# A change to a kernel

A Trainium2 kernel in raw Bass. Each change is traced through the code before it is run; then its result is given, and at the end why.

## The inputs

From the reference program:

~~~python
D_MODEL = 1024
BATCH = 1
SEQ = 128
DEPTH = 4
DEC_BATCH = 1
DEC_SEQ = 256
PAST_LEN = 128
GRID_W = 64
N_MIXERS = 3
N_A = (DEPTH + 2) // 3
N_B = (DEPTH + 1) // 3
N_C = DEPTH // 3
N_MOD = 9
D_FF = ((8 * D_MODEL // 3 + 127) // 128) * 128
EPS = 1e-6
H_A = D_MODEL // 128
DK_A = 128
DV_A = 128
INNER_A = H_A * DV_A
CONV_K = 5
CHUNK = 64
H_B = D_MODEL // 128
DH_B = 64
Q_BLOCK = 128
ROPE_BASE = 10000.0
POOL_WINDOWS = (2, 4, 8, 16)
POOL_GW = D_MODEL // 4
kernel_name = 'hybrid_diffusion_prefix_trunk_step'
F32 = jnp.float32
_drawn_inputs = setup_inputs
def setup_inputs(seed: int = 0) -> dict:
    key = jax.random.key(seed)
    ks = iter(jax.random.split(key, 40))
    D = D_MODEL
    def nrm(shape, s=1.0):
        return jax.random.normal(next(ks), shape, F32) * s
    inp = {}
    inp['x_prompt'] = nrm((BATCH, SEQ, D))
    inp['x_sample'] = nrm((DEC_BATCH, DEC_SEQ, D))
    inp['state_a'] = nrm((DEC_BATCH, N_A, 2, H_A, DK_A, DV_A), 0.1)
    inp['cache_k'] = nrm((DEC_BATCH, N_B, PAST_LEN, H_B, 2 * DH_B))
    inp['cache_v'] = nrm((DEC_BATCH, N_B, PAST_LEN, H_B, 2 * DH_B))
    inp['c'] = nrm((DEC_BATCH, D))
    inp['c_ctx'] = nrm((D,))
    inp['w_mod'] = nrm((DEPTH, D, N_MOD * D), 0.5 * D ** -0.5)
    inp['b_mod'] = nrm((DEPTH, N_MOD * D), 0.01)
    inp['norm_g'] = 1.0 + nrm((DEPTH, 3, D), 0.02)
    inp['ffn_wg'] = nrm((DEPTH, 2, D, D_FF), D ** -0.5)
    inp['ffn_wu'] = nrm((DEPTH, 2, D, D_FF), D ** -0.5)
    inp['ffn_wd'] = nrm((DEPTH, 2, D_FF, D), D_FF ** -0.5)
    inp['a_w_in'] = nrm((N_A, D, 4 * INNER_A + 4 * H_A), D ** -0.5)
    inp['a_conv'] = nrm((N_A, CONV_K, 3 * INNER_A), CONV_K ** -0.5)
    a_val = jax.random.uniform(next(ks), (N_A, 2, H_A), F32, minval=1.0, maxval=16.0)
    inp['a_A_log'] = jnp.log(a_val)
    dt = jnp.exp(jax.random.uniform(next(ks), (N_A, 2, H_A), F32,
                                    minval=math.log(1e-3), maxval=math.log(1e-1)))
    inp['a_dt_bias'] = dt + jnp.log(-jnp.expm1(-dt))
    inp['a_norm_g'] = 1.0 + nrm((N_A, DV_A), 0.02)
    inp['a_w_out'] = nrm((N_A, INNER_A, D), INNER_A ** -0.5)
    inp['b_w_qkv'] = nrm((N_B, D, 3 * H_B * 2 * DH_B), D ** -0.5)
    inp['b_lam'] = nrm((N_B, 4, DH_B), 0.1)
    inp['b_norm_g'] = 1.0 + nrm((N_B, 2 * DH_B), 0.02)
    inp['b_w_out'] = nrm((N_B, H_B * 2 * DH_B, D), (H_B * 2 * DH_B) ** -0.5)
    inp['c_w_pool'] = nrm((N_C, 4, POOL_GW, POOL_GW), POOL_GW ** -0.5)
    inp['c_scale'] = 1.0 + nrm((N_C, D), 0.02)
    inp['final_g'] = 1.0 + nrm((D,), 0.02)
    return inp
def setup_inputs(seed=0):
    import zlib
    import numpy as np
    out = dict(_drawn_inputs(seed))
    spreads = {}
    factors = {'a_norm_g': 8.0, 'b_norm_g': 92.78, 'c_scale': 138.377, 'final_g': 21.105}
    for name, (base, spread) in spreads.items():
        noise = np.random.default_rng([zlib.crc32(name.encode()), seed]).standard_normal(out[name].shape)
        drawn = base * np.exp(spread * noise) if base else spread * noise
        out[name] = __import__('jax').numpy.asarray(drawn.astype(out[name].dtype))
    for name, factor in factors.items():
        out[name] = (out[name] * factor).astype(out[name].dtype)
    return out
~~~

## The kernel

This version passes the check below. Parts that the changes do not touch are left out, as marked.

~~~python
import math
import numpy as np
import concourse.bass as bass
from concourse import mybir
from concourse.alu_op_type import AluOpType as ALU
F32 = mybir.dt.float32
F32R = mybir.dt.float32r
BF16 = mybir.dt.bfloat16
ACT = mybir.ActivationFunctionType
AX = mybir.AxisListType
P = 128
D = 1024
KT = D // P
DEPTH = 4
TP, TS = 128, 256
T = TP + TS
TC = T + 2
NT = T // P
D_FF = 2816
FT = D_FF // P
N_MOD = 9
# ... lines 22 to 26 left out
CHANNEL_SPANS = ((0, TP), (TP, T))
PART = KT * P
POOL_WINDOWS = (2, 4, 8, 16)
GROUP = 4
# ... lines 31 to 33 left out
BLK = 16
AB = 4 * HEADS
MOD_TILES = 2
MOD_UNITS = N_MOD * KT // MOD_TILES
MOD_PROLOGUE = 3 * KT // MOD_TILES
MOD_PER_FFN = 18
# ... lines 40 to 50 left out
ROW_A_LOG, ROW_DT, ROW_LAM, ROWS = 0, 32, 64, 64 + 4 * DH
CONV_PAD = CONV // 2
CONV_W = CONV_PAD + TP + CONV_PAD + TS + CONV_PAD
# ... lines 54 to 62 stand in the diff
AT_NEG_MAX, AT_SUM, AT_RECIP, AT_SCALED, AT_LAM, AT_NEG_LAM, AT_NORM = 16, 24, 32, 40, 44, 46, 47
def weight_phases():
    mixers = (("a_in", 11, 3), ("a_out", 3, 2)), (("b_in", 8, 3), ("b_out", 3, 2)), (("c_in", 1, 2),)
    out = []
    for layer in range(DEPTH):
        out.append(("ffn", FT, 3, 2 * layer))
# ... lines 69 to 73 left out
        self.name, self.units, self.last_parts, self.index = name, units, last_parts, index
# ... lines 75 to 77 left out
class Unit:
    def __init__(self, phase, k, body=0):
        n = phase.n0 + k
        self.phase, self.k = phase, k
        self.n = n + 2 * body
        self.slot = n % 2
        self.landed = 16 * (n // 2 + body + 1)
        self.local = k + 2 * body
        self.parts_before = phase.parts0 + 3 * (k + 2 * body)
        last = k == phase.units - 1
        self.parts = phase.last_parts if last else 3
        self.first_two = isinstance(self.n, int) and self.n < 2
    def split_count(self, q):
        return self.parts_before + q + 1
    def width(self, q):
        return KT * AB if self.phase.name == "a_in" and self.k == self.phase.units - 1 and q == 2 else PART
def build(nc, inp, out, stages=3 * DEPTH):
    phases = []
    for name, units, last, index in weight_phases():
# ... lines 97 to 101 left out
    for ph in phases:
        by_stage.setdefault(stage_of(ph), []).append(ph)
    def phase_of(n):
        return next(ph for ph in phases if ph.n0 <= n < ph.n0 + ph.units)
    def following(unit):
        n = unit.n + 1
        if n >= phases[-1].n0 + phases[-1].units:
            return None
        nxt = phase_of(n)
        return Unit(nxt, n - nxt.n0)
# ... lines 112 to 128 left out
        layer = (f + 1) // 2
# ... lines 130 to 142 left out
    def oT_base(layer):
        return KT * layer
# ... lines 145 to 148 left out
    def place(name, shape, dtype=F32, at=None):
        size = int(np.prod(shape[1:])) * 4
        if at is None:
            at = top[0]
            top[0] += size + (-size) % 32
        assert at + size <= nc.sbuf_usable_end, (name, at + size, nc.sbuf_usable_end)
        return nc.alloc_sbuf_tensor_at(name, shape, dtype, offset=at)
    region_raw = top[0]
    raw = place("raw", [P, 2, 3, PART])
    region_m = top[0]
# ... lines 159 to 163 left out
    xT_hi, xT_lo = xS_hi[:, :, 0:T], xS_lo[:, :, 0:T]
# ... lines 165 to 172 left out
    modv = place("modv", [P, 2, N_MOD * KT, 2])
    scale_col = place("scale_col", [P, KT, 2])
# ... lines 175 to 181 left out
    at_small = place("at_small", [P, 64])
# ... lines 183 to 187 left out
    region_r = top[0]
    KB = 1024
    scratch = place("scratch", [P, 4, SCRATCH_W], at=region_r + 48 * KB)
# ... lines 191 to 195 left out
    xhat = place("xhat", [P, NT, D], at=region_r + 24 * KB)
# ... lines 197 to 200 left out
    final_row = place("final_row", [P, D], at=region_r)
# ... lines 202 to 230 left out
    at_v = place("at_v", [P, NT, D], at=region_r + 24 * KB)
    past_k = place("past_k", [P, D], at=region_r + 36 * KB)
    past_v = place("past_v", [P, D], at=region_r + 40 * KB)
    at_o = place("at_o", [P, NT, HEADS, P], at=region_r)
    rope_a = place("rope_a", [P, D], at=region_r + 44 * KB)
    rope_b = place("rope_b", [P, D], at=region_r + 48 * KB)
    qT = place("qT", [P, HEADS, T], at=region_w)
# ... lines 238 to 246 stand in the diff
    BANK_RSTD, BANK_MOD = 4, 5
    def turned(k, c):
        if c:
            return ps[k // 2][:, k % 2 * TS:k % 2 * TS + TS]
        return ps[6 + k // 4][:, k % 4 * TP:k % 4 * TP + TP]
    PROJ_BANK = (6, 7, 5)
    sem = nc.alloc_semaphore
# ... lines 254 to 264 left out
    scale_ready, diag_ready = sem("scale_ready"), sem("diag_ready")
    gate_mm, gate_ready = sem("gate_mm"), sem("gate_ready")
    res_prod, res_pool, res_dve = sem("res_prod"), sem("res_pool"), sem("res_dve")
    sumsq_ready, rstd_ready, xhat_ready = sem("sumsq_ready"), sem("rstd_ready"), sem("xhat_ready")
    sub_done, first_tap = sem("sub_done"), sem("first_tap")
    tr_ready, xn_ready, xT_ready = sem("tr_ready"), sem("xn_ready"), sem("xT_ready")
# ... lines 271 to 277 left out
    otr_ready, on_ready, ohi_ready, oT_ready = sem("otr_ready"), sem("on_ready"), sem("ohi_ready"), sem("oT_ready")
# ... lines 279 to 292 left out
    qkv_copied, past_in, roped, lam_ready, lam_exp = (sem(s) for s in ("qkv_copied", "past_in", "roped", "lam_ready", "lam_exp"))
    cache_out = sem("cache_out")
# ... lines 295 to 301 stand in the diff
    def vec_of(r):
        return r // 3 % 2, 3 * KT * (r % 3)
    def xn_base(r):
        return KT * tail_index(r // 3)
    def added(r, t):
        return (res_pool, 4 * r + 2 * t + 2) if t < NT - 1 else (res_dve, 2 * r + 2)
    def mod_needed(r):
        layer, which = divmod(r, 3)
# ... lines 310 to 314 left out
    def mod_count(m, i=0):
        if isinstance(m, int) and m <= MOD_PROLOGUE and not (m == MOD_PROLOGUE and i):
            return mod_first_sum, 4 * sum(u < m for u in MOD_ON_DVE) + i
        return mod_sum, 4 * (m - MOD_PROLOGUE) + i
    def mod_column(layer, unit, t, c):
        return modv[:, layer % 2, bass.ds(MOD_TILES * unit + t, 1), c:c + 1].rearrange("p t c -> p (t c)")
    def mod_unit(eng, weights, landed, count, m, layer, unit):
        eng.wait_ge(landed, count)
        for i, (t, c) in enumerate(((0, 0), (1, 0), (0, 1), (1, 1))):
            if not (isinstance(m, int) and m == 0 and i == 0):
                eng.wait_ge(*mod_count(m, i))
            eng.scalar_tensor_tensor(mod_junk[:], weights[:, t], 1.0, cond[:, c], ALU.mult, ALU.mult,
                                     accum_out=mod_column(layer, unit, t, c)).then_inc(mod_count(m, 1)[0], 1)
# ... lines 328 to 332 left out
    class Steps:
        def __init__(self, eng, s):
            self.eng, self.s, self.n = eng, s, 0
        def settle(self, ins):
            self.n += 1
            ins.then_inc(self.s, 1)
            self.eng.wait_ge(self.s, self.n)
    CHUNK_OF = ((0, 0), (1, 2), (2, 1))
# ... lines 341 to 369 left out
    SM_X, SM_G, SM_GC, SM_TOTAL, SM_EG, SM_GLAST, SM_EKD, SM_NBEG, SM_BETA, SM_B, SM_ABS, SM_NSP = range(12)
# ... lines 371 to 390 left out
    def _(sp):
        def load_unit(unit):
# ... lines 393 to 401 left out
            dst = raw[:, unit.slot].rearrange("p q c -> p (q c)")[:, 0:width]
# ... lines 403 to 414 left out
            sp.dma_start(dst, src).then_inc(raw_landed[unit.slot], 16)
        def load_mod(m, slot, layer, unit):
            sp.wait_ge(*mod_count(m - 1))
            src = inp["mod_w"][layer, bass.ds(unit, 1)].rearrange("u p c -> (u p) c")
            sp.dma_start(mod_raw[:, slot].rearrange("p t c -> p (t c)"), src).then_inc(mod_landed[slot], 16)
        sp.dma_start(cond[:].rearrange("p c k -> p (c k)"), inp["cond"].to_broadcast([P, 2 * D])).then_inc(cond_in, 16)
        sp.dma_start(cond_cols, inp["cond_cols"]).then_inc(cond_in, 16)
        for m in range(MOD_PROLOGUE):
            dst, landed, _ = mod_operand(m)
            src = inp["mod_rows"][MOD_ON_PE.index(m)] if m in MOD_ON_PE else inp["mod_w"][0, m]
            sp.dma_start(dst.rearrange("p t c -> p (t c)"), src).then_inc(landed, 16)
            if m >= MOD_PROLOGUE - 2:
                load_unit(Unit(phases[0], m - MOD_PROLOGUE + 2))
        for stage in range(NORMS):
            for ph in by_stage[stage]:
# ... lines 430 to 435 stand in the diff
                                    sp.wait_ge(w_dve[2 * d + quad], event("dve", 2 * d + quad, 0, 2, "o"))
                        if last:
                            load_unit(Unit(ph, ph.units - 2))
                            load_unit(Unit(ph, ph.units - 1))
                        for u in range(2):
                            if not (ph.n0 == 0 and first) and not last:
                                load_unit(Unit(ph, u, 0 if first else b))
                            for step, m, slot, _, layer in mod_steps(f, b, first, last):
                                if step == u:
                                    load_mod(m, slot, layer, m - MOD_UNITS * layer)
                            if f == 0 and last and u == 0 and stages > 1:
                                load_unit(Unit(by_stage[1][0], 0))
                        for step, m, slot, _, layer in mod_steps(f, b, first, last):
                            if step == 2:
                                load_mod(m, slot, layer, m - MOD_UNITS * layer)
                    bodies(sp, FT // 2, load_body)
                elif ph.name == "a_out":
                    a = ph.index // 3
                    for quad in range(2):
                        hs = heads_of(quad)
                        for d in range(2):
                            j = 2 * d + quad
                            sp.wait_ge(w_act[j], event("act", j, a, 0, "st"))
                            sp.dma_start(out["state"][a, d, hs].rearrange("h k v -> k h v"), state[:, d, hs]).then_inc(state_stored, 16)
                    sp.wait_ge(state_stored, 16 * (4 * a + 4))
                    for d in range(2):
                        sp.dma_start(state[:, d], inp["state_a"][a, d].rearrange("h k v -> k h v")).then_inc(state_in, 16)
                    for j in range(4):
                        sp.wait_ge(w_mm[j], event("mm", j, a, 2, "vn"))
# ... lines 465 to 483 left out
    def _(pool):
        steps = Steps(pool, pool_seq)
        pool.dma_start(cols[:], inp["cols"]).then_inc(consts_in, 16)
        pool.dma_start(ident[:], inp["ident"]).then_inc(consts_in, 16)
# ... lines 488 to 490 left out
        pool.dma_start(tri[:], inp["tri"]).then_inc(consts_in, 16)
        pool.dma_start(rope_tab[:], inp["rope_tab"]).then_inc(consts_in, 16)
        pool.dma_start(rows[:], inp["rows"].to_broadcast([P, ROWS])).then_inc(consts_in, 16)
# ... lines 494 to 503 left out
        def residual(r):
            for t in range(NT - 1):
                for half in range(2):
                    span = slice(512 * half, 512 * half + 512)
                    pool.wait_ge(res_prod, 6 * r + 2 * t + half + 1)
                    pool.tensor_tensor(x[:, t, span], x[:, t, span], xhat[:, t, span], ALU.add).then_inc(res_pool, 1)
            for t in range(NT):
                norm_root(r + 1, t)
        def mixer_root():
# ... lines 513 to 524 stand in the diff
            pool.wait_ge(qkv_copied, 8 * NT)
            pool.dma_start(out["cache_k"], at_k[:, 0]).then_inc(cache_out, 16)
            pool.dma_start(out["cache_v"], at_v[:, 0]).then_inc(cache_out, 16)
        def delta_net(layer):
            a = layer // 3
            pool.wait_ge(xT_ready, xT_base(3 * layer + 1) + KT)
            pool.memset(scratch[:, 0:2], 0.0).then_inc(pad_zero, 1)
            pool.wait_ge(*mod_count(MOD_UNITS * (DEPTH if a else 1)))
            pool.dma_start(dn_const[:], inp["dn_const"]).then_inc(mask_in, 16)
# ... lines 534 to 539 left out
            for e, (c, quad) in enumerate(MAP_ORDER[:4]):
                for d in range(2):
# ... lines 542 to 546 left out
                    for b in range(4):
                        rows_of = slice(32 * b, 32 * b + 32)
# ... lines 549 to 580 left out
            for w in range(1, WAVES):
# ... lines 582 to 593 left out
                for j in range(4):
# ... lines 595 to 600 left out
                    else:
# ... lines 602 to 604 left out
                        pool.tensor_tensor(W_O[2][j], W_O[2][j], dn_o[:, CHUNK_OF[2][d], heads_of(quad)], ALU.add).then_inc(w_pool[j], 1)
                if w == 1:
                    spread_next(1)
            for n, j in enumerate(OUT_ORDER):
# ... lines 609 to 611 left out
                root(slice(at, at + GROUP), P, o_root)
        for r in range(NORMS):
            kind = ("ffn", "abca"[r // 3], "ffn")[r % 3]
# ... lines 615 to 622 stand in the diff
                attention(r // 3)
# ... lines 624 to 630 stand in the diff
            dst = out["y_prompt"] if t == 0 else out["y_sample"][(t - 1) * P:t * P]
            pool.dma_start(dst, xhat[:, t]).then_inc(stored, 16)
    @block.scalar
    def _(act):
        steps = Steps(act, act_seq)
        def round_part(unit, q):
            if q >= unit.parts:
                return
            if q == 0:
                act.wait_ge(raw_landed[unit.slot], unit.landed)
            if not unit.first_two:
                which, count = release(unit, q)
                act.wait_ge(part_done[which], count)
            w = unit.width(q)
            act.activation(split_hi[:, unit.slot, q, 0:w], raw[:, unit.slot, q, 0:w], ACT.Copy).then_inc(hi_ready, 1)
        def round_unit(unit):
            for q in range(3):
                round_part(unit, q)
# ... lines 649 to 657 left out
        act.wait_ge(*mod_count(6))
# ... lines 659 to 661 left out
        def gate_rows(r, rows=range(4), banks=range(4)):
            for i, bank in zip(rows, banks):
                act.wait_ge(gate_mm, 4 * r + i + 1)
                act.activation(gate_bc[:, i // 2, (i % 2) * 512:(i % 2) * 512 + 512], ps[bank][:], ACT.Copy).then_inc(gate_ready, 1)
        def square(r, t):
            act.wait_ge(*added(r - 1, t))
            act.activation(xhat[:, t], x[:, t], ACT.Square, accum_out=sumsq[:, t:t + 1]).then_inc(sumsq_ready, 1)
        def ffn_norm(r, f):
            if r:
                square(r, 0)
            act.wait_ge(scale_ready, r + 1)
            for c, (lo, hi) in enumerate(CHANNEL_SPANS):
                for k in range(KT):
# ... lines 675 to 678 left out
                    ins = act.activation(xT_hi[:, k, lo:hi], turned(k, c), ACT.Copy, scale=scale_col[:, k, c:c + 1])
                    if c == 0 and k % 4 == 3:
                        ins.then_inc(hi_first, 1)
                    if c and k % 2:
                        ins.then_inc(hi_rest, 1)
            if r:
# ... lines 685 to 710 stand in the diff
            def body(b, first, last):
                for u in range(2):
                    k = u if first else ph.units - 2 + u if last else u
                    unit = Unit(ph, k, 0 if first or last else b)
                    nxt = following(unit) if (last and u == 1) else Unit(ph, k + 1, 0 if first or last else b)
                    j = unit.local
                    par = u % 2
# ... lines 718 to 720 left out
                    if first and u == 0:
                        act.wait_ge(rstd_mm, f + 1)
                        act.activation(rstd_bc[:, 0:T], ps[BANK_RSTD][:, 0:T], ACT.Copy).then_inc(rstd_copied, 1)
# ... lines 724 to 732 left out
                    act.activation(hid_hi[:, par], hidden[:, par], ACT.Copy).then_inc(hid_hi_done, 1)
# ... lines 734 to 740 left out
        def proj_a(ph):
            a = ph.index // 3
            def copy_padded(i, w, unit, q):
# ... lines 744 to 746 left out
                for c, (lo, hi) in enumerate(CHANNEL_SPANS):
                    pad = CONV_PAD * (c + 1)
# ... lines 749 to 757 left out
            def silu(i, w):
                act.wait_ge(conv_step, CONV_STEPS * (24 * a + i + 1))
                for c, (lo, hi) in enumerate(CHANNEL_SPANS):
                    pad = 2 * CONV_PAD * c // 2
                    dst = qkvz[:, bass.ds(i, 1), lo:hi].rearrange("p o c -> p (o c)")
                    ins = act.activation(dst, scratch[:, 2 + w % 2, lo + pad:hi + pad], ACT.Silu)
                ins.then_inc(conv_silu, 1)
            def body(b, first):
                for u in range(2):
                    unit = Unit(ph, u, 0 if first else b)
                    nxt = Unit(ph, u + 1, 0 if first else b)
# ... lines 769 to 873 left out
        def tail(layer, kind, out_ph):
# ... lines 875 to 891 left out
            nxt = following(Unit(out_ph, out_ph.units - 1))
            if nxt:
                round_unit(nxt)
        def attention(ph):
# ... lines 896 to 899 left out
            for k in range(ph.units):
                unit = Unit(ph, k)
                for t in range(NT):
# ... lines 903 to 905 left out
                    lo, end = 3 * P * k, 3 * P * (k + 1)
# ... lines 907 to 913 left out
            for h in range(HEADS):
                act.wait_ge(head_tr, 2 * h + 1)
                act.activation(qT[:, h], ps[h % 2][:, 0:T], ACT.Copy, scale=DH ** -0.5).then_inc(q_head, 1)
            items = NT * HEADS
            for i in range(items + 2):
                if i < items:
                    par, slot, keys = i % 2, i % PROBS, P if i % NT == 0 else T
# ... lines 921 to 928 left out
                if i >= 2:
                    j = i - 2
                    par, keys = j % 2, P if j % NT == 0 else T
# ... lines 932 to 934 left out
                    act.activation(probT[:, par, 0:keys], ps[4 * par + 2][:, 0:keys], ACT.Copy).then_inc(pT_copied, 1)
            act.wait_ge(ao_done, items)
            act.wait_ge(ao_copied, items)
# ... lines 938 to 948 stand in the diff
            if kind == "f":
# ... lines 950 to 956 stand in the diff
                tail(r // 3, "a", phs[1])
            if kind == "b":
                attention(phs[0])
                tail(r // 3, "b", phs[1])
            if kind == "c":
                pooling(phs[0])
        norm(NORMS)
    @block.vector
    def _(dve):
        steps = Steps(dve, dve_seq)
        def rest_part(unit, q):
            if q >= unit.parts:
                return
            w = unit.width(q)
            dve.wait_ge(hi_ready, unit.split_count(q))
            dve.tensor_tensor(split_lo[:, unit.slot, q, 0:w], raw[:, unit.slot, q, 0:w],
                              f32(split_hi[:, unit.slot, q, 0:w]), ALU.subtract).then_inc(lo_ready, 1)
        def rest_unit(unit):
            for q in range(3):
                rest_part(unit, q)
        def vectors(r):
            par, v0 = vec_of(r)
            dve.wait_ge(*mod_count(mod_needed(r)))
# ... lines 980 to 983 left out
        def gates(r):
# ... lines 985 to 987 left out
            par, v0 = vec_of(r)
# ... lines 989 to 1002 left out
        def scales(r):
            par, v0 = vec_of(r)
# ... lines 1005 to 1007 left out
        def normalised_rows(r):
            for t in range(NT):
                dve.wait_ge(rstd_ready, NT * r + t + 1)
                dve.tensor_scalar(xhat[:, t], x[:, t], rstd[:, t:t + 1], None, ALU.mult).then_inc(xhat_ready, 1)
        def ffn_norm(r, f):
            par, v0 = vec_of(r)
# ... lines 1014 to 1017 left out
            for c, (lo, hi) in enumerate(CHANNEL_SPANS):
# ... lines 1019 to 1025 left out
                for k in range(KT):
# ... lines 1027 to 1032 left out
                    ins = dve.scalar_tensor_tensor(xT_lo[:, k, lo:hi], turned(k, c), scale_col[:, k, c:c + 1],
                                                   f32(xT_hi[:, k, lo:hi]), ALU.mult, ALU.subtract)
                    if c:
                        ins.then_inc(xT_ready, 1)
            if r == 0 or by_stage[r - 1][0].name == "ffn":
                rest_part(unit, 2)
            for t in range(NT):
                dve.wait_ge(rstd_ready, NT * r + t + 1)
# ... lines 1041 to 1051 stand in the diff
                steps.settle(dve.tensor_copy(xT_hi[:, k], row))
                dve.tensor_tensor(xT_lo[:, k], row, f32(xT_hi[:, k]), ALU.subtract).then_inc(xT_ready, 1)
        def ffn(ph, r):
            f = ph.index
            s0 = FT * f
            def body(b, first, last):
                if last and r + 1 < NORMS:
                    gates(r + 1)
                for u in range(2):
# ... lines 1061 to 1063 left out
                    nxt = following(unit) if (last and u == 1) else Unit(ph, k + 1, body_of)
                    j = unit.local
                    par = u % 2
# ... lines 1067 to 1072 left out
                    dve.tensor_tensor(gate_n[:, par], ps[BANK_GATE][:, 0:TC], rstd_bc[:], ALU.mult).then_inc(gate_norm, 1)
# ... lines 1074 to 1076 left out
                    dve.tensor_tensor(up_n[:, par], ps[BANK_UP][:, 0:TC], rstd_bc[:], ALU.mult).then_inc(up_norm, 1)
# ... lines 1078 to 1106 left out
        def proj_a(ph):
            a = ph.index // 3
            def convolve(i, w):
                dve.wait_ge(first_tap, 24 * a + i + 1)
                for tap in range(1, CONV):
                    weight = cols[:, bass.ds(COL_CONV + 24 * CONV * a + CONV * i + tap, 1)]
                    for part, (lo, hi) in enumerate(CONV_PARTS):
                        src, dst = scratch[:, w % 2, lo + tap:hi + tap], scratch[:, 2 + w % 2, lo:hi]
# ... lines 1115 to 1286 left out
        def tail(layer, kind, out_ph):
# ... lines 1288 to 1313 left out
            nxt = following(Unit(out_ph, out_ph.units - 1))
            if nxt:
                rest_unit(nxt)
        def attention(ph):
# ... lines 1318 to 1335 left out
            for i in range(items + 3):
                if i < items:
                    par, slot, keys = i % 2, i % PROBS, P if i % NT == 0 else T
# ... lines 1339 to 1343 left out
                if 1 <= i <= items:
# ... lines 1345 to 1353 left out
                    dve.scalar_tensor_tensor(p0, p1, second, p0, ALU.mult, ALU.add).then_inc(prob_done, 1)
# ... lines 1355 to 1358 left out
        def rotate():
            dve.wait_ge(qkv_copied, 6 * NT)
            groups = D // DH
            for t in range(1, NT):
                cos = rope_tab[:, t - 1, 0:1].to_broadcast([P, groups, DH])
                sin = rope_tab[:, t - 1, 1].rearrange("p (o b i f) -> p o b i f", o=1, b=2, i=2)
                for v in (at_q, at_k):
# ... lines 1366 to 1369 left out
                    for i in range(2):
                        s4 = sin[:, :, :, i].to_broadcast([P, groups, 2, DH // 4])
                        ins = dve.tensor_tensor(r4[:, :, :, i], x4[:, :, :, 1 - i], s4, ALU.mult)
                    steps.settle(ins)
                    dve.tensor_tensor(v[:, t], rope_a[:], rope_b[:], ALU.add).then_inc(roped, 1)
# ... lines 1375 to 1406 stand in the diff
            mod_unit(dve, *mod_operand(m), m, 0, m)
        dve.wait_ge(consts_in, 16 * CONSTS)
        dve.wait_ge(mod_mm, len(MOD_ON_PE))
        of_pe = modv[:, 0].rearrange("p (u w) c -> p u (w c)", w=2 * MOD_TILES)[:, 0:len(MOD_ON_PE), 2 * MOD_TILES:4 * MOD_TILES]
# ... lines 1411 to 1413 left out
        for r in range(NORMS):
            phs = by_stage[r]
            kind = phs[0].name[0]
            if r == 0:
                scales(0)
            if kind == "f":
# ... lines 1420 to 1426 stand in the diff
                        mod_unit(dve, mod_raw[:, slot], mod_landed[slot], landed, m, layer, m - MOD_UNITS * layer)
            if kind == "a":
# ... lines 1429 to 1431 left out
            if kind == "b":
                attention(phs[0])
                tail(r // 3, "b", phs[1])
            if kind == "c":
                pooling(phs[0])
            if r + 1 < NORMS and kind in "bc":
# ... lines 1438 to 1444 stand in the diff
    @block.tensor
    def _(pe):
        def three(out, w_hi, w_lo, a_hi, a_lo, start, stop, weights_stationary=True):
            pairs = ((w_hi, a_hi), (w_hi, a_lo), (w_lo, a_hi))
            for i, (w, a) in enumerate(pairs if weights_stationary else ((w_hi, a_hi), (w_lo, a_hi), (w_hi, a_lo))):
# ... lines 1450 to 1452 left out
        def gate_rows(r, rows=range(4), banks=range(4)):
            pe.wait_ge(diag_ready, 2 * r + 2)
            for i, bank in zip(rows, banks):
# ... lines 1456 to 1458 left out
                pe.matmul(ps[bank][:], ones[:], d[:, (i % 2) * 512:(i % 2) * 512 + 512], start=True, stop=True).then_inc(gate_mm, 1)
        def ffn_norm(r, f):
            if r == 0:
                pe.wait_ge(x_in, 16 * NT)
            for t in range(NT):
# ... lines 1464 to 1467 left out
                for k in range(KT):
                    at = (t - 1) * P
                    dst = turned(k, 1)[:, at:at + P] if t else turned(k, 0)
# ... lines 1471 to 1475 left out
        def rstd_rows(r, f):
            pe.wait_ge(rdiag_ready, NT * (f + 1))
            if r:
                pe.wait_ge(gate_ready, 4 * r + 2)
# ... lines 1480 to 1485 stand in the diff
                for t in range(NT):
                    if not first:
                        pe.wait_ge(xhat_ready, NT * (r // 3) + t + 1)
                    for k in range(first, first + KT // 2):
                        ins = pe.transpose(ps[NORM_BANK[k]][:, t * P:(t + 1) * P], xhat[:, t, k * P:(k + 1) * P], ident[:])
                        if t == NT - 1:
                            ins.then_inc(tr_ready, 1)
# ... lines 1493 to 1777 left out
        def attention(ph):
# ... lines 1779 to 1811 left out
            for i in range(items + 3):
                if i < items:
                    h, t, par = i // NT, i % NT, i % 2
# ... lines 1815 to 1822 left out
                if 2 <= i < items + 2:
                    j = i - 2
                    par, tiles = j % 2, 1 if j % NT == 0 else NT
# ... lines 1826 to 1831 left out
                if i >= 3:
                    j = i - 3
                    h, t, par = j // NT, j % NT, j % 2
# ... lines 1835 to 1838 left out
                    values = [at_v[:, 0, c]] if t == 0 else [at_v[:, 1, c], at_v[:, 2, c], past_v[:, c]]
                    for b, v in enumerate(values):
# ... lines 1841 to 1852 stand in the diff
                        c = slice(512 * side + 256 * kk, 512 * side + 256 * kk + 256)
                        ins = three(ps[2 * t + q][:, 256 * side:256 * side + 256], split_hi[:, unit.slot, q, c],
                                    split_lo[:, unit.slot, q, c], xT_hi[:, 2 * g + kk, tok], xT_lo[:, 2 * g + kk, tok],
# ... lines 1856 to 1861 stand in the diff
            w = weights.rearrange("p t c -> p (t c)")
            pe.wait_ge(landed, count)
# ... lines 1864 to 1871 left out
        for r in range(NORMS):
            phs = by_stage[r]
            kind = phs[0].name[0]
# ... lines 1875 to 1889 left out
def shape_constants():
# ... lines 1891 to 1900 left out
    dn_const = np.concatenate(levels + [blocks] + masks, axis=1)
    nf = DH // 4
    inv = (np.float32(10000.0) ** (-np.arange(nf, dtype=np.float32) / np.float32(nf))).astype(np.float32)
    tok = np.arange(TS)
    row = (tok // 64).astype(np.float32)[:, None] * inv
    col = (tok % 64).astype(np.float32)[:, None] * inv
# ... lines 1907 to 1920 stand in the diff
    z = shape_constants()
    by_tile = lambda w, n: w.reshape(KT, P, n, P).transpose(2, 1, 0, 3).reshape(n, P, PART)
    ffn = []
    for i in range(DEPTH):
        for h in range(2):
            parts = [by_tile(a["ffn_wg"][i, h], FT), by_tile(a["ffn_wu"][i, h], FT), a["ffn_wd"][i, h].reshape(FT, P, D)]
# ... lines 1927 to 1937 left out
    rows_of = lambda w: f(w.reshape(KT, P, D).transpose(1, 0, 2).reshape(P, KT * D))
# ... lines 1939 to 1957 left out
def program(nc, arrays, stages=3 * DEPTH):
    inp = {n: nc.dram_tensor(n, list(v.shape), F32, kind="ExternalInput").ap() for n, v in arrays.items()}
# ... lines 1960 to 1971 left out
~~~

## The check

Each version is built for the chip and then run in the instruction-level simulator with its race detector on. The run must end, and the outputs must be finite and agree with the reference within bounds. A version can fail by a data race, a semaphore race, a deadlock, NaN or inf, wrong values, a read of memory that it has not written, or a refusal by the build. The simulator fills memory that was never written with NaN and refuses most reads of bytes that still belong to an earlier tile.

## Change 1, to the kernel above

~~~diff
--- before.py
+++ after.py
@@ -54,9 +54,7 @@
 CONV_OUT = CONV_W - 2 * CONV_PAD
 CONV_PARTS = ((0, CONV_OUT // 2), (CONV_OUT // 2, CONV_OUT))
 CONV_STEPS = (CONV - 1) * len(CONV_PARTS)
-POOL_PAD = max(POOL_WINDOWS) // 2
-POOL_W = POOL_PAD + TP + POOL_PAD + TS + POOL_PAD
-POOL_OUT = POOL_W - 2 * POOL_PAD
+POOL_MEANS = P + 4 * TP + 4 * 2 * TS
 SCRATCH_W = 392
 LAM_INIT = 0.8 - 0.6 * math.exp(-0.3)
 PROBS = 4
@@ -238,9 +236,12 @@
     kT = place("kT", [P, HEADS, T + PAST], at=region_w + 12 * KB)
     prob = place("prob", [P, PROBS, 2, T], at=region_w + 28 * KB)
     probT = place("probT", [P, 2, T], at=region_w + 40 * KB)
-    hpad = place("hpad", [P, KT, POOL_W], at=region_r)
-    pool_tmp = place("pool_tmp", [P, 3, POOL_W], at=region_r + 14 * KB)
-    inv_count = place("inv_count", [P, 4, POOL_OUT], at=region_r + 36 * KB)
+    pool_means = place("pool_means", [P, POOL_MEANS], at=region_m)
+    neg_eye, mean_prompt, mean_sample = pool_means[:, 0:P], pool_means[:, P:P + 4 * TP], pool_means[:, P + 4 * TP:POOL_MEANS]
+    pool_mean = place("pool_mean", [P, 2, T], at=region_r + 12 * KB)
+    pool_diff = place("pool_diff", [P, 2, T], at=region_r + 15 * KB)
+    neg_shift = at_small[:, 48:64].rearrange("p (k c) -> p k c", c=2)
+    POOL_BANKS = ((6, 7), (1, 3))
     ps = [nc.alloc_psum_tensor(f"bank{i}", [P, 512], F32) for i in range(8)]
     BANK_GATE, BANK_UP = 6, 7
     NORM_BANK = (6, 7, 4, 5, 0, 1, 2, 3)
@@ -295,7 +296,7 @@
     head_tr, q_head, k_head = sem("head_tr"), sem("q_head"), sem("k_head")
     score_done, max_done, exp_done, prob_done = (sem(s) for s in ("score_done", "max_done", "exp_done", "prob_done"))
     pT_done, pT_copied, ao_done, ao_copied = (sem(s) for s in ("pT_done", "pT_copied", "ao_done", "ao_copied"))
-    hpad_zero, hpad_ready, count_in = sem("hpad_zero"), sem("hpad_ready"), sem("count_in")
+    means_in, mean_ready, neg_shift_ready, final_in = (sem(n) for n in ("means_in", "mean_ready", "neg_shift_ready", "final_in"))
     CONSTS = 5
     def f32(ap):
         return ap.bitcast(F32)
@@ -430,6 +431,8 @@
                 if ph.name == "ffn":
                     f = ph.index
                     def load_body(b, first, last):
+                        if f == 5 and first:
+                            sp.wait_ge(tr_ready, KT * 3)
                         if f == 1 and first:
                             for d in range(2):
                                 for quad in range(2):
@@ -513,12 +516,9 @@
             for t in range(NT):
                 pool.wait_ge(oss_ready, t + 1)
                 root(slice(HEADS * t, HEADS * t + HEADS), P, orstd_ready)
-        def pool_setup(r):
-            pool.dma_start(inv_count[:].rearrange("p g t -> p (g t)"),
-                           inp["inv_count"].to_broadcast([P, 4 * POOL_OUT])).then_inc(count_in, 16)
-            pool.wait_ge(gate_mm, 4 * r + 4)
-            pool.wait_ge(res_dve, 2 * r)
-            pool.memset(hpad[:], 0.0).then_inc(hpad_zero, 1)
+        def load_means():
+            pool.wait_ge(*mod_count(MOD_UNITS + 4 * MOD_PER_FFN))
+            pool.dma_start(pool_means[:], inp["pool_means"]).then_inc(means_in, 16)
         def attention(layer):
             pool.dma_start(past_k[:], inp["past_k"]).then_inc(past_in, 16)
             pool.dma_start(past_v[:], inp["past_v"]).then_inc(past_in, 16)
@@ -615,8 +615,8 @@
             if r == 0:
                 for t in range(NT):
                     norm_root(0, t)
-            if kind == "c":
-                pool_setup(r)
+            if r == 6:
+                load_means()
             if kind == "a":
                 delta_net(r // 3)
             if kind == "b":
@@ -624,7 +624,7 @@
                 mixer_root()
             if r == NORMS - 1:
                 pool.wait_ge(gate_mm, 4 * NORMS)
-                pool.dma_start(final_row[:], inp["final_g"].to_broadcast([P, D])).then_inc(count_in, 16)
+                pool.dma_start(final_row[:], inp["final_g"].to_broadcast([P, D])).then_inc(final_in, 16)
             residual(r)
         for t in range(NT):
             pool.wait_ge(y_ready, t + 1)
@@ -685,26 +685,24 @@
                 square(r, 1)
                 square(r, 2)
                 gate_rows(r, (0, 1), (4, 5))
-        def norm(r, to_pad=False):
+        def norm(r):
             for t in range(NT):
                 square(r, t)
             if r == NORMS:
                 return
             gate_rows(r)
+            if r % 3 == 1 and r // 3 == 2:
+                return
             par, v0 = vec_of(r)
             act.wait_ge(scale_ready, r + 1)
             for k in range(KT):
                 act.wait_ge(tr_ready, KT * (r // 3) + k + 1)
-                if k >= 4 and not to_pad:
+                if k >= 4:
                     act.wait_ge(xT_ready, xT_base(r) + k - 3)
-                if k == 0 and to_pad:
-                    act.wait_ge(hpad_zero, 1)
                 for c, (lo, hi) in enumerate(CHANNEL_SPANS):
-                    pad = POOL_PAD * (c + 1)
-                    dst = hpad[:, k, lo + pad:hi + pad] if to_pad else scratch[:, k % 4, lo:hi]
-                    ins = act.activation(dst, ps[NORM_BANK[k]][:, lo:hi], ACT.Identity,
+                    ins = act.activation(scratch[:, k % 4, lo:hi], ps[NORM_BANK[k]][:, lo:hi], ACT.Identity,
                                          bias=modv[:, par, v0 + k, c:c + 1], scale=scale_col[:, k, c:c + 1])
-                ins.then_inc(hpad_ready if to_pad else xn_ready, 1)
+                ins.then_inc(xn_ready, 1)
         def ffn(ph, r):
             f = ph.index
             s0 = FT * f
@@ -938,11 +936,28 @@
             act.wait_ge(prob_done, items)
             act.wait_ge(cache_out, 32)
         def pooling(ph):
-            round_unit(following(Unit(ph, 0)))
             layer = ph.index
-            for k in range(KT):
-                act.wait_ge(on_ready, KT * layer + k + 1)
-                act.activation(xT_hi[:, k], scratch[:, k % 4, 0:T], ACT.Copy).then_inc(ohi_ready, 1)
+            r = 3 * layer + 1
+            par, v0 = vec_of(r)
+            nxt = following(Unit(ph, 0))
+            act.wait_ge(scale_ready, r + 1)
+            act.wait_ge(neg_shift_ready, 1)
+            for k in range(KT + 1):
+                if k < KT:
+                    act.wait_ge(tr_ready, KT * layer + k + 1)
+                    if k >= 2:
+                        act.wait_ge(on_ready, KT * layer + k - 1)
+                    for c, (lo, hi) in enumerate(CHANNEL_SPANS):
+                        ins = act.activation(pool_mean[:, k % 2, lo:hi], ps[POOL_BANKS[k % 2][0]][:, lo:hi], ACT.Identity,
+                                             bias=modv[:, par, v0 + k, c:c + 1], scale=scale_col[:, k, c:c + 1])
+                    ins.then_inc(mean_ready, 1)
+                if k:
+                    act.wait_ge(on_ready, KT * layer + k)
+                    for c, (lo, hi) in enumerate(CHANNEL_SPANS):
+                        ins = act.activation(xT_hi[:, k - 1, lo:hi], pool_diff[:, (k - 1) % 2, lo:hi], ACT.Identity, bias=neg_shift[:, k - 1, c:c + 1])
+                    ins.then_inc(ohi_ready, 1)
+                if k in (3, 5, 7):
+                    round_part(nxt, k // 2 - 1)
         for r in range(NORMS):
             phs = by_stage[r]
             kind = phs[0].name[0]
@@ -950,7 +965,7 @@
                 ffn_norm(r, phs[0].index)
                 ffn(phs[0], r)
             else:
-                norm(r, to_pad=kind == "c")
+                norm(r)
             if kind == "a":
                 proj_a(phs[0])
                 delta_net(r // 3)
@@ -1041,11 +1056,11 @@
                 dve.tensor_scalar(rstd_diag[:, t], ident[:], rstd[:, t:t + 1], None, ALU.mult).then_inc(rdiag_ready, 1)
             if r == 0:
                 gates(0)
-        def norm(r, to_pad=False):
+        def norm(r):
             normalised_rows(r)
+            if r // 3 == 2:
+                return
             rest_part(Unit(by_stage[r][0], 0), 2)
-            if to_pad:
-                return
             for k in range(KT):
                 dve.wait_ge(xn_ready, xn_base(r) + k + 1)
                 row = scratch[:, k % 4, 0:T]
@@ -1375,32 +1390,29 @@
                     dve.wait_ge(roped, 2 * (t - 1) + (1 if v is at_q else 2))
         def pooling(ph):
             layer = ph.index
-            dve.wait_ge(count_in, 16)
-            def rest(k):
-                dve.wait_ge(ohi_ready, KT * layer + k + 1)
-                dve.tensor_tensor(xT_lo[:, k], scratch[:, k % 4, 0:T], f32(xT_hi[:, k]), ALU.subtract).then_inc(oT_ready, 1)
-            for k in range(KT):
-                dve.wait_ge(hpad_ready, k + 1)
-                a, b = pool_tmp[:, 0], pool_tmp[:, 1]
-                steps.settle(dve.tensor_tensor(a[:, 1:POOL_W], hpad[:, k, 0:POOL_W - 1], hpad[:, k, 1:POOL_W], ALU.add))
-                reach = 1
-                for _ in range(k // 2):
-                    lo, hi = 2 * reach, POOL_W - 2 * reach
-                    steps.settle(dve.tensor_tensor(b[:, lo:hi], a[:, lo - reach:hi - reach], a[:, lo + reach:hi + reach], ALU.add))
-                    a, b = b, a
-                    reach *= 2
-                mean = pool_tmp[:, 2, 0:POOL_OUT]
-                steps.settle(dve.tensor_tensor(mean, a[:, POOL_PAD:POOL_PAD + POOL_OUT], inv_count[:, k // 2], ALU.mult))
-                for c, (lo, hi) in enumerate(CHANNEL_SPANS):
-                    gap = POOL_PAD * c
-                    ins = dve.tensor_tensor(scratch[:, k % 4, lo:hi], mean[:, lo + gap:hi + gap],
-                                            hpad[:, k, lo + gap + POOL_PAD:hi + gap + POOL_PAD], ALU.subtract)
-                ins.then_inc(on_ready, 1)
+            r = 3 * layer + 1
+            par, v0 = vec_of(r)
+            nxt = following(Unit(ph, 0))
+            dve.tensor_scalar(neg_shift, modv[:, par, v0:v0 + KT], -1.0, None, ALU.mult).then_inc(neg_shift_ready, 1)
+            dve.wait_ge(neg_shift_ready, 1)
+            for k in range(KT + 1):
+                if k < KT:
+                    dve.wait_ge(mean_ready, k + 1)
+                    if k >= 2:
+                        dve.wait_ge(ohi_ready, KT * layer + k - 1)
+                        dve.wait_ge(oT_ready, oT_base(layer) + k - 1)
+                    for c, (lo, hi) in enumerate(CHANNEL_SPANS):
+                        ins = dve.scalar_tensor_tensor(pool_diff[:, k % 2, lo:hi], ps[POOL_BANKS[k % 2][1]][:, lo:hi], scale_col[:, k, c:c + 1],
+                                                       pool_mean[:, k % 2, lo:hi], ALU.mult, ALU.add)
+                    ins.then_inc(on_ready, 1)
                 if k:
-                    rest(k - 1)
-                if k == KT // 2:
-                    rest_unit(following(Unit(ph, 0)))
-            rest(KT - 1)
+                    dve.wait_ge(ohi_ready, KT * layer + k)
+                    for c, (lo, hi) in enumerate(CHANNEL_SPANS):
+                        ins = dve.scalar_tensor_tensor(xT_lo[:, k - 1, lo:hi], pool_diff[:, (k - 1) % 2, lo:hi], neg_shift[:, k - 1, c:c + 1],
+                                                       f32(xT_hi[:, k - 1, lo:hi]), ALU.add, ALU.subtract)
+                    ins.then_inc(oT_ready, 1)
+                if k in (4, 6, 8):
+                    rest_part(nxt, k // 2 - 2)
         for m in MOD_ON_DVE:
             if m == 0:
                 dve.wait_ge(cond_ready, 2)
@@ -1420,7 +1432,7 @@
                 ffn_norm(r, phs[0].index)
                 ffn(phs[0], r)
             else:
-                norm(r, to_pad=kind == "c")
+                norm(r)
             if r == 1:
                 for step, m, slot, landed, layer in mod_steps(0, 0, False, True):
                     if step == 2:
@@ -1438,7 +1450,7 @@
                 gates(r + 1)
             residual(r, Unit(phs[-1], phs[-1].units - 1))
         dve.wait_ge(rstd_ready, NT * NORMS + NT)
-        dve.wait_ge(count_in, 16 * (stages > 7) + 16)
+        dve.wait_ge(final_in, 16)
         for t in range(NT):
             steps.settle(dve.tensor_scalar(xhat[:, t], x[:, t], rstd[:, t:t + 1], None, ALU.mult))
             dve.tensor_tensor(xhat[:, t], xhat[:, t], final_row[:], ALU.mult).then_inc(y_ready, 1)
@@ -1480,6 +1492,8 @@
             pe.matmul(ps[BANK_RSTD][:, 0:T], ones[:], rstd_diag[:].rearrange("p t c -> p (t c)"), start=True, stop=True).then_inc(rstd_mm, 1)
         def norm(r):
             gate_rows(r)
+            if r // 3 == 2:
+                return
             for first in (0, KT // 2):
                 if first:
                     pe.wait_ge(gate_ready, 4 * r + 4)
@@ -1841,12 +1855,25 @@
                         ins = pe.matmul(ps[4 * par + 3][:, 0:P], probT[:, par, b * P:(b + 1) * P], v, start=b == 0, stop=b == len(values) - 1)
                     ins.then_inc(ao_done, 1)
         def pooling(ph):
-            pe.wait_ge(hpad_ready, KT)
+            layer = ph.index
+            r = 3 * layer + 1
             unit = Unit(ph, 0)
-            for g in range(4):
+            def means(k):
+                g, (to_mean, to_neg) = k // 2, POOL_BANKS[k % 2]
+                if k >= 2:
+                    pe.wait_ge(on_ready, KT * layer + k - 1)
+                rows_of = [xhat[:, t, k * P:(k + 1) * P] for t in range(NT)]
+                pe.matmul(ps[to_mean][:, 0:TP], rows_of[0], mean_prompt[:, g * TP:(g + 1) * TP], start=True, stop=True)
+                for t in (1, 2):
+                    at = (2 * g + t - 1) * TS
+                    pe.matmul(ps[to_mean][:, TP:T], rows_of[t], mean_sample[:, at:at + TS], start=t == 1, stop=t == 2)
+                for t in range(NT):
+                    ins = pe.matmul(ps[to_neg][:, t * P:(t + 1) * P], rows_of[t], neg_eye, start=True, stop=True)
+                ins.then_inc(tr_ready, 1)
+            def group(g):
                 q, side = g // 2, g % 2
                 pe.wait_ge(lo_ready, unit.split_count(q))
-                pe.wait_ge(oT_ready, oT_base(ph.index) + 2 * g + 2)
+                pe.wait_ge(oT_ready, oT_base(layer) + 2 * g + 2)
                 for t in range(NT):
                     tok = slice(t * P, (t + 1) * P)
                     for kk in range(2):
@@ -1856,6 +1883,16 @@
                                     kk == 0, kk == 1, weights_stationary=False)
                 if side:
                     ins.then_inc(part_done[q], 1)
+            pe.wait_ge(means_in, 16)
+            pe.wait_ge(gate_ready, 4 * r + 4)
+            pe.wait_ge(xhat_ready, NT * (layer + 1))
+            for k in range(KT):
+                means(k)
+                if k in (4, 6):
+                    group(k // 2 - 2)
+            pe.wait_ge(on_ready, KT * (layer + 1))
+            group(2)
+            group(3)
         pe.wait_ge(cond_ready, 1)
         for i, m in enumerate(MOD_ON_PE):
             weights, landed, count = mod_operand(m)
@@ -1907,14 +1944,20 @@
     c = np.concatenate([np.cos(row), np.cos(row), np.cos(col), np.cos(col)], axis=1)
     s = np.concatenate([-np.sin(row), np.sin(row), -np.sin(col), np.sin(col)], axis=1)
     rope = np.stack([c, s], axis=1).astype(np.float32).reshape(2, P, 2, DH).transpose(1, 0, 2, 3)
-    counts = np.zeros((4, POOL_OUT), np.float32)
-    for g, w in enumerate(POOL_WINDOWS):
-        for lo, n in ((0, TP), (TP + POOL_PAD, TS)):
+    def window_means(n):
+        out = []
+        for w in POOL_WINDOWS:
             t = np.arange(n)
-            counts[g, lo:lo + n] = 1.0 / (np.clip(t + w // 2, 0, n) - np.clip(t - w // 2, 0, n))
+            lo, hi = np.clip(t - w // 2, 0, n), np.clip(t + w // 2, 0, n)
+            inside = (t[:, None] >= lo[None]) & (t[:, None] < hi[None])
+            out.append(inside / (hi - lo).astype(np.float32)[None])
+        return np.stack(out).astype(np.float32)
+    prompt = window_means(TP).transpose(1, 0, 2).reshape(P, 4 * TP)
+    sample = window_means(TS).reshape(4, 2, P, TS).transpose(2, 0, 1, 3).reshape(P, 8 * TS)
+    pool_means = np.concatenate([-np.eye(P, dtype=np.float32), prompt, sample], axis=1)
     f = np.ascontiguousarray
     return {"ident": np.eye(P, dtype=np.float32), "tri": f(tri), "dn_const": f(dn_const), "rope_tab": f(rope),
-            "inv_count": f(counts.reshape(1, 4 * POOL_OUT))}
+            "pool_means": f(pool_means)}
 def lay_out(a):
     f = np.ascontiguousarray
     a = {k: np.asarray(v) for k, v in a.items()}
~~~

### Trace

1. The diff, hunk by hunk.
- Constants: POOL_PAD, POOL_W and POOL_OUT go; POOL_MEANS = 128 + 512 + 2048 = 2688.
- Placement: `pool_means` at region_m; `pool_mean` at region_r + 12 KB; `pool_diff` at + 15 KB; `neg_shift` in `at_small` columns 48..63; `POOL_BANKS` (6,7) and (1,3).
- Semaphores: hpad_zero, hpad_ready and count_in go; means_in, mean_ready, neg_shift_ready and final_in come.
- SP: a `tr_ready` wait at the head of f == 5's first body.
- Pool: `pool_setup` becomes `load_means`, called at r == 6; `final_in` replaces `count_in`.
- ACT: `norm` returns early at r = 7; `pooling` is rewritten, with three `round_part(nxt, ...)` calls.
- DVE: `norm` returns early for layer 2; `pooling` is rewritten, with three `rest_part` calls; the final wait changes.
- PE: `norm` returns after `gate_rows` for layer 2; `pooling` does means by matmul, then groups.
- Host: `inv_count` becomes `pool_means`.

2. Spaces. `pool_means` takes 2688 * 4 = 10752 bytes from region_m. `pool_mean` takes 2 * 384 * 4 = 3072 bytes, exactly 12 to 15 KB, and `pool_diff` takes 15 to 18 KB; `xhat` starts at 24 KB and is clear of both. `neg_shift` needs 8 * 2 = 16 columns, 48..63 of 64. AT_NORM begins at 47; its width is left out, but attention is a whole layer earlier.

3. Does `load_means` overwrite live modulation weights? It waits for `mod_count(36 + 72)`, so 108 units must be summed. Layers 0 to 2 hold 36 * 3 = 108 units, and f = 4 does the last 18 of them at r = 6. The pool queue stands before `residual(6)`, and DVE's f = 4 modulation sums do not need that residual. The wait can be met, and the earlier units have been read by then. What else lies in region_m is left out.

4. The opposite direction: f = 5 loads modulation units again, perhaps over `pool_means`. SP now has `if f == 5 and first: sp.wait_ge(tr_ready, KT * 3)`, that is 24. The `norm` transposes give 8 in layer 0 and 8 in layer 1. In layer 2 the PE `norm` returns, and each `means(k)` adds one on its last matmul. TensorE matmuls complete in program order, per the Trainium skill's tensor engine page. So 24 means all eight `means` have finished reading, which protects the bytes. The question is what else SP holds back while it waits.

5. What follows that wait on SP. It stands at the head of `load_body`, before every load of f = 5. The weight order for layer 2 is ffn index 4, `c_in`, ffn index 5. Unit 0 of f = 5 is loaded by `if not (ph.n0 == 0 and first) and not last: load_unit(Unit(ph, u, 0 if first else b))`, with u = 0 in the first body. Its n0 is not 0, so the load really is issued there, behind the wait. The only early load printed is for `by_stage[1][0]` at f == 0. Lines 465 to 483 are left out; a second load of the same unit there would make the slot's `landed` count 16 * (n // 2 + 1) disagree.

6. Who needs unit 0 of f = 5 during pooling? ACT has `nxt = following(Unit(ph, 0))`, which is that unit since `c_in` has one unit. At k = 3, `round_part(nxt, 3 // 2 - 1)` is `round_part(nxt, 0)`, and q == 0 makes `act.wait_ge(raw_landed[unit.slot], unit.landed)`. So ACT's fourth trip needs a DMA that SP has not yet issued.

7. Run ACT by hand. k = 0: `tr_ready` 17, mean_ready 1. k = 1: `tr_ready` 18, mean_ready 2, then `on_ready` 17 and ohi for 0. k = 2: `tr_ready` 19, `on_ready` 17, mean_ready 3, then `on_ready` 18 and ohi for 1. k = 3: `tr_ready` 20, `on_ready` 18, mean_ready 4, then `on_ready` 19 and ohi for 2, then the raw_landed wait. ACT is in order, so mean_ready stays 4 until the DMA lands.

8. Run DVE. k = 3 needs mean_ready 4, which exists, together with ohi_ready 18 and the matching oT; it raises on_ready to 20, then does the low part of 2. k = 4 waits for `mean_ready` 5, which ACT will not give. `on_ready` stays 20.

9. Run PE. means(0) and means(1) have no buffer wait; means(2) needs on_ready 17, means(3) 18, means(4) 19. group(0) needs lo_ready for the `c_in` unit's part 0 and oT for 0 and 1, both obtainable. means(5) waits for on_ready 16 + 5 - 1 = 20, which is met, so tr_ready becomes 22. means(6) waits for on_ready 21, which needs DVE's k = 4. PE stops with `tr_ready` = 22.

10. Does anything else raise `tr_ready` to 24? ACT's wait `KT * layer + k + 1` takes the count as eight per mixer, and the printed increments are `norm` and `means`. Layer 3's norm comes later on the same PE queue. The cycle is therefore: SP waits for means(7); means(6) waits for DVE k = 4; DVE waits for ACT k = 4; ACT waits for raw_landed; raw_landed waits for SP. Could `bodies` skip `first` for f = 5? Its code is left out, but the f == 1 guard relies on the same flag.

11. Might the slot's raw_landed be satisfied by older loads? `landed` is 16 * (n // 2 + body + 1), one full step above the previous unit of that slot. Only this unit's DMA supplies it, so no.

12. The remaining places. Banks: group(0) and group(1) use 2t + 0 = 0, 2 and 4, disjoint from 6, 7, 1 and 3; groups 2 and 3 use 1, 3 and 5 and wait for on_ready 24. That order covers ACT's reads too, since on_ready follows mean_ready. Gate rows in banks 0..3 are drained by `gate_ready` 4r + 4.

13. Operands. DVE's `scalar_tensor_tensor` takes one PSUM tensor input and one SBUF, which is legal. The matmul outputs are at most 256 columns. In bank 6 the sample pair uses columns 128..383, with start on t = 1 only, and the prompt group is already closed. `final_in` has one increment of 16. The mean minus the negated eye plus the shift cancels correctly: scale * mean + shift - scale * xhat - shift.

14. Weighing. Placement, bank use and arithmetic hold on the printed lines. The new SP wait and the ACT rounding at k = 3 form a cycle that no schedule avoids, with tr_ready stuck at 22 of 24. No earlier race or refusal shows. The forecast is a hang in the pooling stage, with the small reserve resting on the unseen SP lines.

Verdict before the run: it deadlocks (chance of passing: 4 in 100).

### Result

The version deadlocked.

~~~text
DeadlockException: Deadlock detected!
simulate(): machine quiescent with 41 timeline(s) still parked — deadlock:
  core 0 I-1293: parked on SemWait { wait: SyncWait { sync_type: semaphore, id: 133, ant_name: Some("res_prod"), wait_mode: sem_ge_imm, wait_value: Some(43), wait_reg: None }, receive_overhead_ns: 35 }
  core 0 I-16117: parked on SemWait { wait: SyncWait { sync_type: semaphore, id: 168, ant_name: Some("on_ready"), wait_mode: sem_ge_imm, wait_value: Some(21), wait_reg: None }, receive_overhead_ns: 29 }
[cut]
~~~

## Trying a fix

Step 10's cycle: `on_ready` 21 is `means(6)`'s wait, and `res_prod` 43 is the pool engine's `residual(7)`. The rest of the message is cut. SP must issue unit 0 before its `tr_ready` 24 wait, yet still hold back every f == 5 `load_mod`.

~~~diff
--- before.py
+++ after.py
@@ -432,6 +432,4 @@
                     f = ph.index
                     def load_body(b, first, last):
-                        if f == 5 and first:
-                            sp.wait_ge(tr_ready, KT * 3)
                         if f == 1 and first:
                             for d in range(2):
@@ -444,4 +442,6 @@
                             if not (ph.n0 == 0 and first) and not last:
                                 load_unit(Unit(ph, u, 0 if first else b))
+                            if f == 5 and first and u == 0:
+                                sp.wait_ge(tr_ready, KT * 3)
                             for step, m, slot, _, layer in mod_steps(f, b, first, last):
                                 if step == u:
~~~

Unit 0 goes into `raw`, below region_m, so it needs no protection from the `pool_means` readers. Its landing releases ACT at k = 3, and `tr_ready` can reach 24. Unit 1 stays behind the wait, but pooling rounds only unit 0. Every f == 5 modulation load still follows the wait. The remaining risk is a second fault in the first complete pooling run, such as an overlap with a left-out placement; it looks smaller than the cure. Chance of passing: 80 in 100.

The patched version passed the check.

The run confirms the cure: unit 0 is loaded before the `tr_ready` wait, so the cycle is gone and the rest of the change holds in the simulator; the patched version was not run on a chip. It takes back nothing of the pooling. Unit 1 of f == 5 still waits for all eight `means`, as in the failing version, although `raw` does not need that order. The patch also rested on the left-out lines of `load_unit`, whose own waits are not shown; the pass shows that they do not close the cycle again.

## Why change 1 failed

A queue runs in order, so a wait placed to protect one buffer also holds back every later DMA on that queue, including loads into other buffers. SP's queue shows this in `load_body`. Before the change no printed SP wait at that point depended on pooling, and `hpad`, `pool_tmp` and `inv_count` lay in region_r, so unit 0's load could land while pooling ran.

A chip would hang too (not run): the semaphore waits cannot be satisfied, which the Trainium skill's page on debugging hangs names as a cause.

The trace in hindsight. The forecast was right. Steps 5 to 9 decided it: the held-back load, ACT's `raw_landed` wait at k = 3, `on_ready` stuck at 20 and `tr_ready` at 22.

A phrase in step 13 is false: "The mean minus the negated eye". The product with `neg_eye` already holds the negated `xhat` and is added by `ALU.mult, ALU.add`; the formula that follows it is right. Step 5's "The only early load printed" overlooks the prologue, where SP loads the first two units of `phases[0]` ahead of their `load_body`; neither belongs to f == 5, so the forecast does not change.

Steps 3, 5 and 10 leaned on left-out lines: region_m's other contents, SP's later lines and `bodies`. The deadlock, with the pass of the patched version, settles the last two: no other load of unit 0 and no other `tr_ready` increment broke the cycle. What shares region_m stays unshown, but the patched version passed the check with `pool_means` placed there.

To carry over. When a wait is added to a DMA-issuing queue to protect a reused buffer, list every DMA queued behind it and check that none is needed, directly or through other engines, by the work which must raise the awaited semaphore, prefetches of the next phase's first unit included.
